# A change to a kernel

A Trainium2 kernel in raw Bass for eight cores. Each change is traced through the code before it is run; then its result is given, and at the end why.

## The inputs

From the reference program:

~~~python
D_MODEL = 1024
BATCH = 4
SEQ = 8192
DEPTH = 1
CHUNK = 64
MIX_WIDTH = D_MODEL
CONV_WIDTH = MIX_WIDTH // 2
CONV_GROUPS = 8
CONV_K = 3
GMLP_WIDTH = MIX_WIDTH - CONV_WIDTH
GMLP_HEADS = 8
GMLP_HEAD_DIM = GMLP_WIDTH // GMLP_HEADS
GMLP_BLOCK = 128
D_FF = 4 * D_MODEL
IN_PROJ = 3 * CONV_WIDTH + 2 * GMLP_WIDTH
EPS = 1e-6
kernel_name = "hybrid_conv_gmlp_parallel_block"
def setup_inputs(seed: int = 0) -> dict:
    key = jax.random.key(seed)
    ks = jax.random.split(key, 16)
    f32 = jnp.float32
    nrm = lambda k, shape, scale: (jax.random.normal(k, shape, f32) * scale)
    return {
        "x": jax.random.normal(ks[0], (BATCH, SEQ, D_MODEL), f32),
        "norm1_g": 1.0 + nrm(ks[1], (DEPTH, D_MODEL), 0.02),
        "w_in": nrm(ks[2], (DEPTH, D_MODEL, IN_PROJ), D_MODEL ** -0.5),
        "conv_w": nrm(ks[3], (DEPTH, CONV_WIDTH, CONV_K), CONV_K ** -0.5),
        "gmlp_ln_g": 1.0 + nrm(ks[4], (DEPTH, GMLP_WIDTH), 0.02),
        "gmlp_ln_b": nrm(ks[5], (DEPTH, GMLP_WIDTH), 0.02),
        "gmlp_ws": nrm(ks[6], (DEPTH, GMLP_HEADS, GMLP_BLOCK, GMLP_BLOCK), GMLP_BLOCK ** -0.5),
        "gmlp_bs": 1.0 + nrm(ks[7], (DEPTH, GMLP_HEADS, GMLP_BLOCK), 0.02),
        "out_norm_conv_g": 1.0 + nrm(ks[8], (DEPTH, CONV_WIDTH), 0.02),
        "out_norm_gmlp_g": 1.0 + nrm(ks[9], (DEPTH, GMLP_WIDTH), 0.02),
        "w_out": nrm(ks[10], (DEPTH, MIX_WIDTH, D_MODEL), MIX_WIDTH ** -0.5),
        "norm2_g": 1.0 + nrm(ks[11], (DEPTH, D_MODEL), 0.02),
        "w_up": nrm(ks[12], (DEPTH, D_MODEL, D_FF), D_MODEL ** -0.5),
        "w_down": nrm(ks[13], (DEPTH, D_FF, D_MODEL), D_FF ** -0.5),
        "final_g": 1.0 + nrm(ks[14], (D_MODEL,), 0.02),
    }
~~~

## The kernel

This version passes the check below. Parts that the changes do not touch are left out, as marked.

~~~python
import contextlib
import itertools
import numpy as np
import concourse.bass as bass
import concourse.mybir as mybir
from concourse.bass_utils import run_bass_kernel_spmd
F32 = mybir.dt.float32
BF16 = mybir.dt.bfloat16
ALU = mybir.AluOpType
AF = mybir.ActivationFunctionType
NCORES = 8
D = 1024
# ... lines 13 to 15 left out
MT = 512
NMT = TOK // MT
NGRP = NMT // 2
# ... lines 19 to 26 left out
        self.e = e
        self.had = {}
    def wait_ge(self, sem, value):
        if value > self.had.get(id(sem), 0):
            self.e.wait_ge(sem, value)
            self.had[id(sem)] = value
def step(work, n=1):
# ... lines 34 to 46 stand in the diff
        out[key] = (i, ad, n)
        ad += n - 1
    return out
def root_counts():
    order = []
# ... lines 52 to 59 stand in the diff
FAST = {(g, p) for g in range(NGRP) for p in range(3)}
FASTU = {(g, p) for g in range(NGRP) for p in (1, 2)}
MATS = ("B11", "B21", "T1", "T2", "T3", "B22", "T4")
PRODUCT = {"B11": "P1", "B21": "P2", "B22": "P3", "T4": "P4", "T1": "P5", "T2": "P6", "T3": "P7"}
T_ORDER = ("T1", "T3", "T2", "T4")
T_PIECES = (("", 0), ("u", 1), ("", 1), ("u", 2), ("", 2))
UNITS = 16
def ring_plan():
    place, held, count, at, old = {}, {}, [0] * UNITS, 0, [None] * UNITS
    for g in range(NGRP):
        names = [("V", 2), ("X", 2), ("CB", 4), ("U", 2), ("O", 4)]
        for p in range(4):
            names += [(("u" + m, p), 1) for m in MATS] if (g, p) in FASTU else [(("up", p), 4)]
            names += [((m, p), 1) for m in MATS] if (g, p) in FAST else [(("dn", p), 4)]
        for name, n in names:
            by_unit = g > 0 or name not in ("V", "X", "CB", "U") and name[0].lstrip("u") not in ("T1", "T3", "T4")
            units = []
            for i in range(n):
                u = (at + i) % UNITS
                count[u] += by_unit
                units.append((u, count[u]))
# ... lines 81 to 85 left out
def build_program():
# ... lines 87 to 103 left out
    ROOTS = root_counts()
    U = {}
    es = contextlib.ExitStack()
    with es:
        def sb(name, shape, dt):
            return es.enter_context(nc.sbuf_tensor(name, shape, dt))
        def sem(name):
            return es.enter_context(nc.semaphore(name))
        X = [sb(f"X{i}", [128, 8, MT], F32) for i in range(3)]
# ... lines 113 to 116 left out
        RS = [sb(f"RS{i}", [128, MT], F32) for i in range(2)]
        RSF = [sb(f"RSF{i}", [128, MT], F32) for i in range(2)]
# ... lines 119 to 138 left out
        LNR = sb("LNR", [128, 4], F32)
# ... lines 140 to 150 left out
        WSF = [RSF[i][:, :].rearrange("p (h i) -> p h i", h=4) for i in range(2)]
# ... lines 152 to 166 left out
        s_wq = {(n, j): sem(f"wq_landed_{n}{j}") for n in ("X", "CB", "U") for j in range(4 if n == "CB" else 2)}
# ... lines 168 to 178 left out
        s_sq = sem("squares")
# ... lines 180 to 186 left out
        s_vh = sem("v_normed")
        s_hh = sem("halo_normed")
        s_hr = sem("halo_rstd")
        s_hq = sem("halo_squared")
        s_ch = sem("halo_c")
        s_tap = sem("conv_tap")
# ... lines 193 to 198 stand in the diff
        s_tx = sem("tail_added")
        s_ts = sem("tail_squared")
        s_tf = sem("tail_scaled")
        s_dv = sem("dve_own")
        s_ac = sem("act_own")
        def pcol(base, k):
# ... lines 205 to 223 left out
        def at_value(m, p, fc):
            plain = [(h, pp) for h in range(NGRP) for pp in range(4) if (h, pp) not in FASTU]
            return 8 * plain.index((m // 2, p)) + fc + 1
        def root_unused(q, i):
            for (k, m), j in ROOTS.items():
                if j == i - 2 and k == "fn":
                    q.wait_ge(s_fn, 8 * m + 8)
                elif j == i - 2 and k[0] == "y":
                    q.wait_ge(s_yn[m % 2], yn_value(m, k[1], 3))
        def width(name):
            return 1024 if name in ("CB", "O") or name[0] in ("up", "dn") else 512
# ... lines 235 to 239 left out
        SM_PLAIN = (("S3", 0), ("S3", 1), ("S1", 0), ("S2", 0), ("S4", 0), ("S1", 1), ("S2", 1), ("S4", 1))
        SM_FAST = (("S1", 0), ("S2", 0), ("S3", 0), ("S4", 0), ("S1", 1), ("S2", 1), ("S3", 1), ("S4", 1))
        def sm_count(g, p, name, h):
            order = SM_FAST if (g, p) in FASTU else SM_PLAIN
            return 8 * sorted(FAST).index((g, p)) + order.index((name, h)) + 1
# ... lines 245 to 254 left out
        def last_read(g, name):
# ... lines 256 to 260 left out
            if name[0] in ("up", "dn"):
                return (name[0], b, name[1], 7)
            up = "u" if name[0][0] == "u" else ""
            return (up + PRODUCT[name[0].lstrip("u")], g, name[1], 3)
# ... lines 265 to 272 left out
        def _(e):
# ... lines 274 to 311 left out
            def stat(key, m):
                i, ad, n = SUMS[key, m]
                ps, done = take((key, m), SB)
                q.wait_ge(s_ad, ad + n - 1)
                ones = ONESE if n == 4 else ONESD
                e.matmul(ps[:, :], lhsT=ones[:, :], rhs=SSUM[i % 2][:, :], start=True, stop=True).then_inc(done, 1)
            def stat_le(m):
# ... lines 319 to 321 left out
                else:
                    src = SSUM[SUMS["n1", m][0] % 2]
# ... lines 324 to 338 left out
            def v_tile(m, ts, between=None):
                g, hm = m // 2, m % 2
                for t in ts:
                    if between:
                        between(t)
                    ps, done = take(("v", m, t))
                    for k in range(8):
                        wait_ht(m, False, k)
                        if g > 0:
                            wait_w(g, "V", k)
                        ins = e.matmul(ps[:, :], lhsT=HT[:, hm, k, t * 128:(t + 1) * 128], rhs=weight(g, "V", k, 0, 512),
                                       start=k == 0, stop=k == 7)
                    ins.then_inc(done, 1)
# ... lines 352 to 404 left out
            def out_proj(m, stats, early=0):
                split = []
                for dc in range(early):
                    split.append(take(("out", m, dc)))
                    out_part(m, dc, range(0, 4), *split[dc])
                for dc in range(8):
                    if dc in stats:
                        stats[dc]()
                    if dc < early:
                        out_part(m, dc, range(4, 8), *split[dc])
                    else:
                        out_part(m, dc, range(8), *take(("out", m, dc)))
            def up(m, p, stats=()):
                hm = m % 2
                for fc in range(8):
                    if fc in stats:
                        stats[fc]()
                    ps, done = take(("up", m, p, fc))
                    for k in range(8):
                        wait_w(m // 2, ("up", p), k)
                        wait_ht(m, True, k)
                        ins = e.matmul(ps[:, :], lhsT=weight(m // 2, ("up", p), k, fc * 128),
                                       rhs=HT[:, hm, k, :], start=k == 0, stop=k == 7)
                    ins.then_inc(done, 1)
            def down(m, p, close=False, stats=()):
                hm = m % 2
                def part(dc, ks, ps, done):
                    q.wait_ge(s_at[hm], at_value(m, p, ks[-1]))
                    project(ps[:, :], done, m // 2, ("dn", p), dc * 128, lambda k: ATY[:, hm * 8 + k, :], ks)
                two = []
                if close:
                    two = [take(("dn", m, p, dc)) for dc in range(2)]
                    for ks in (range(0, 6), range(6, 8)):
                        for dc in range(2):
                            part(dc, ks, *two[dc])
                for dc in range(len(two), 8):
                    if dc in stats:
                        stats[dc]()
                    part(dc, range(8), *take(("dn", m, p, dc)))
            def product(up, g, p, step, mat, j, rhs, ready, bank=None):
                ps, done = take((up + step, g, p, j), bank)
                for k in range(4):
                    ready(k)
                    wait_w(g, (up + mat, p), k)
                    ins = e.matmul(ps[:, :], lhsT=weight(g, (up + mat, p), k, 128 * j), rhs=rhs(k),
                                   start=bank is None and k == 0, stop=k == 3, skip_group_check=True)
                ins.then_inc(done, 1)
            def fast_up(g, p, stats=()):
                def scaled(h, lo):
                    return lambda k: q.wait_ge(s_hs[h], 8 * g + lo + k + 1)
                def summed(name):
                    return lambda k: q.wait_ge(s_us, us_count(g, name, k // 2))
                def s_rhs(name):
                    return lambda k: us(name, k // 2)[:, k % 2, :]
                def at(step, j):
                    return U["u" + step, g, p, j][0]
                for u, pair in enumerate(((0, 1), (2, 3))):
                    for j in pair:
                        product("u", g, p, "P1", "B11", j, lambda k: HT[:, 0, k, :], scaled(0, 0))
                        product("u", g, p, "P2", "B21", j, lambda k: HT[:, 0, 4 + k, :], scaled(0, 4))
                    for j in pair:
                        product("u", g, p, "P6", "T2", j, s_rhs("S2"), summed("S2"), at("P1", j))
                    if u in stats:
                        stats[u]()
                    for j in pair:
                        product("u", g, p, "P5", "T1", j, s_rhs("S1"), summed("S1"))
                        product("u", g, p, "P7", "T3", j, s_rhs("S3"), summed("S3"), at("P1", j))
                    for j in pair:
                        product("u", g, p, "P4", "T4", j, lambda k: HT[:, 1, 4 + k, :], scaled(1, 4), at("P1", j))
                        product("u", g, p, "P3", "B22", j, s_rhs("S4"), summed("S4"), at("P5", j))
            def fast_down(g, p):
                a, b = 2 * g, 2 * g + 1
                def acts(quad):
                    def ready(k):
                        if (g, p) in FASTU:
                            q.wait_ge(s_c[quad], quad_base(g, p) + k + 1)
                        else:
                            q.wait_ge(s_at[quad[0] == "2"], at_value((a, b)[quad[0] == "2"], p, k + 4 * (quad[1] == "2")))
                    return ready
                def summed(name):
                    return lambda k: q.wait_ge(s_sm, sm_count(g, p, name, k // 2))
                def at(step, j):
                    return U[step, g, p, j][0]
                for pair in ((0, 1), (2, 3)):
                    for j in pair:
                        product("", g, p, "P1", "B11", j, lambda k: ATY[:, k, :], acts("11"))
                    for j in pair:
                        product("", g, p, "P2", "B21", j, lambda k: ATY[:, 4 + k, :], acts("12"))
                    for j in pair:
                        product("", g, p, "P5", "T1", j, lambda k: SM[:, k, :], summed("S1"))
                        product("", g, p, "P6", "T2", j, lambda k: SM[:, 4 + k, :], summed("S2"), at("P1", j))
                    for j in pair:
                        product("", g, p, "P7", "T3", j, lambda k: SM[:, 8 + k, :], summed("S3"), at("P1", j))
                        product("", g, p, "P3", "B22", j, lambda k: SM[:, 12 + k, :], summed("S4"), at("P5", j))
                    for j in pair:
                        product("", g, p, "P4", "T4", j, lambda k: ATY[:, 12 + k, :], acts("22"), at("P1", j))
            q.wait_ge(s_cst, 1)
            warm(120, SB)
            ss = take(("n1", 0), SB)
# ... lines 504 to 533 left out
            v_tile(1, (3,))
            ss = take(("n1", 1), SB)
# ... lines 536 to 558 left out
            stat("ya", 0)
            conv_part(1, 2, "C")
            conv_part(1, 3, "C")
            stat("yb", 0)
            conv_part(1, 2, "B")
            conv_part(1, 3, "B")
            for c in range(4):
                su(1, c)
            for g in range(NGRP):
# ... lines 568 to 574 stand in the diff
                    for c in range(4):
                        if c == 1:
                            stat("n1", b)
                        if c == 3:
                            stat_le(b)
                        su(a, c)
                    v_tile(b, range(4), lambda t: stat("ya", a) if t == 2 else None)
                    for c in range(4):
                        for which in "CXB":
                            conv_part(b, c, which)
                            if c == 0 and which == "C":
                                stat("yb", a)
                    for c in range(4):
                        su(b, c)
                if g == 0:
# ... lines 590 to 600 stand in the diff
                up(a, 3)
                if last:
                    down(a, 3, close=True)
                else:
                    down(a, 3, close=True, stats={3: lambda: stat("n1", a + 2), 6: lambda: stat_le(a + 2)})
                up(b, 3, {2: lambda: stat("fn", a)})
                if not last:
                    down(b, 3, close=True)
            b = NMT - 1
            for hf in range(2):
                lo = hf * HM
                def tail_part(dc, ks, ps, done):
                    q.wait_ge(s_at[1], at_value(b, 3, ks[-1]))
                    project(ps[:, 0:HM], done, NGRP - 1, ("dn", 3), dc * 128, lambda k: ATY[:, 8 + k, lo:lo + HM], ks)
# ... lines 615 to 637 left out
        def _(e):
# ... lines 639 to 648 left out
            def read_before(key):
                b, n = U[key]
                q.wait_ge(free[b], n)
            def adds(key, m):
                i, ad, n = SUMS[key, m]
                acc = SACC[i % 2]
                for c in range(1, n):
                    j = ad + c - 1
                    if c == 1:
                        q.wait_ge(s_sf, i + 1)
                    q.wait_ge(s_sq, j + 1)
                    if c > 1:
                        q.wait_ge(s_ad, j)
                    if c < n - 1:
                        dst = acc
                    else:
                        dst = SSUM[i % 2]
                        before = [k for k, v in SUMS.items() if v[0] == i - 2]
                        for k in before:
                            b, u = U[("le", k[1]) if k[0] == "n1" else k]
                            q.wait_ge(full[b], u)
                        if i < 2:
                            b, u = U["le", i]
                            q.wait_ge(full[b], u)
                    e.tensor_tensor(out=dst[:, :], in0=acc[:, :], in1=SQF[j % 2][:, :], op=ALU.add).then_inc(s_ad, 1)
                    yield
            def y_root(m, which):
                ps, done = landed(("y" + which, m))
                r = RS[ROOTS["y" + which, m] % 2]
                root_unused(q, ROOTS["y" + which, m])
                e.scalar_tensor_tensor(out=r[:, :], in0=MS[m % 2][:, :], scalar=EPS, in1=ps[:, :], op0=ALU.mult,
                                       op1=ALU.add).then_inc(done, 1)
            def y_scale(m, which):
                src = ybuf(m, which)
                gb, eb = (GCONV, 0) if which == "a" else (GGM, 4)
                i = ROOTS["y" + which, m]
                for c in range(4):
                    q.wait_ge(s_rs, i + 1)
                    e.scalar_tensor_tensor(out=ATY[:, (m % 2) * 8 + eb + c, :], in0=src[:, c, :], scalar=pcol(gb, c),
# ... lines 688 to 698 stand in the diff
                v = ps[:, 0:4 * HW].rearrange("p (t j) -> p t j", t=4)
                if m > 1:
                    q.wait_ge(s_lnm, 2 * (m - 2) + 2)
                e.tensor_scalar(out=LNE[:, m % 2, :], in0=v[:, :, 0], scalar1=8.0 * EPS if m < 2 else EPS,
                                scalar2=EPS * EPS, op0=ALU.mult, op1=ALU.add).then_inc(done, 1)
            def v_variance_sums(m, u):
                ts = slice(2 * u, 2 * u + 2)
                q.wait_ge(s_lns, 8 * (m - 2) + 4 * u + 4)
                q.wait_ge(s_lnb, 2 * m - 2 + u + 1)
                w = mark(e.tensor_scalar(out=LNM[:, ts, 0], in0=LNS[:, 0, ts], scalar1=1.0 / 512.0, scalar2=None,
                                         op0=ALU.mult))
                q.wait_ge(s_dv, w)
                w = mark(e.tensor_tensor(out=LNS[:, 2, ts], in0=LNM[:, ts, 0], in1=LNM[:, ts, 0], op=ALU.mult))
                q.wait_ge(s_dv, w)
                mark(e.scalar_tensor_tensor(out=LNM[:, ts, 1], in0=LNS[:, 1, ts], scalar=1.0 / 512.0,
                                            in1=LNS[:, 2, ts], op0=ALU.mult, op1=ALU.subtract))
            def v_variance(m, u):
                ts = slice(2 * u, 2 * u + 2)
                q.wait_ge(s_dv, own[0])
                read_before(("le", m))
                e.tensor_tensor(out=LNM[:, ts, 1], in0=LNM[:, ts, 1], in1=LNE[:, m % 2, ts],
                                op=ALU.add).then_inc(s_lnm, 1)
            def v_bias(m, u):
                ts = slice(2 * u, 2 * u + 2)
                q.wait_ge(s_lnr, 2 * m + u + 1)
                e.scalar_tensor_tensor(out=LNB[:, ts], in0=LNM[:, ts, 0], scalar=-1.0, in1=LNR[:, ts], op0=ALU.mult,
                                       op1=ALU.mult).then_inc(s_lnb, 1)
# ... lines 726 to 741 left out
            def take_rl():
                i = rl[0]
                rl[0] = (i + 1) % 4
                if i in rl_read:
                    read_before(rl_read[i])
                return i
            def conv_c(m, c):
# ... lines 749 to 752 left out
                e.tensor_tensor(out=RL[i][:, :], in0=ps[:, :], in1=R2[m % 2][:, :], op=ALU.mult).then_inc(done, 1)
                return i
            def conv_x(m, c, i):
# ... lines 756 to 761 left out
                read_before(("C", m, c))
                e.tensor_tensor(out=zb[:, 2:2 + MT], in0=ps[:, :], in1=RL[i][:, :], op=ALU.mult).then_inc(done, 1)
                return z
            def conv_join(m, c, z):
# ... lines 766 to 769 left out
                read_before(("X", m, c))
                tail_of[c] = mark(e.tensor_copy(out=ZT[:, c, :], in_=zb[:, MT:MT + 2]))
                return w
            def conv_tap(m, c, z, t, w):
# ... lines 774 to 776 left out
                w = mark(e.scalar_tensor_tensor(out=y[:, c, :], in0=zb[:, t:t + MT], scalar=pcol(CW, 3 * c + t),
                                                in1=y[:, c, :], op0=ALU.mult, op1=ALU.add))
                if t == 0:
                    z_read.append(w)
# ... lines 781 to 783 left out
            def conv_b(m, c, w):
# ... lines 785 to 787 left out
                e.tensor_tensor(out=y[:, c, :], in0=ps[:, :], in1=y[:, c, :], op=ALU.mult).then_inc(done, 1)
# ... lines 789 to 807 left out
            def conv_pair(m, cs, work=(), n=0):
                ii = [conv_c(m, c) for c in cs]
                zz = [conv_x(m, c, i) for c, i in zip(cs, ii)]
                if m == 0:
# ... lines 812 to 815 left out
                    e.tensor_tensor(out=ZH[:, 2 * hc:2 * hc + 2, :], in0=v[:, :, HW:2 * HW], in1=CH[:, 2 * hc:2 * hc + 2, :],
                                    op=ALU.mult).then_inc(done, 1)
                    read_before(("hz", hc))
# ... lines 819 to 826 left out
            def su(m, c, work=(), n=0):
# ... lines 828 to 832 left out
                e.scalar_tensor_tensor(out=RL[i][:, :].rearrange("p (t i) -> p t i", t=4),
                                       in0=ps[:, :].rearrange("p (t i) -> p t i", t=4), scalar=pcol(GLN, c), in1=bias,
                                       op0=ALU.mult, op1=ALU.add).then_inc(done, 1)
                step(work, n and 1)
                ps, done = landed(("U", m, c))
                read_before(("S", m, c))
                e.tensor_tensor(out=y[:, c, :], in0=ps[:, :], in1=RL[i][:, :], op=ALU.mult).then_inc(done, 1)
                step(work, n - 1 if n else 0)
            added = {}
            def add_x(key, m, dc):
                ps, done = landed(key)
                if (m, dc) in added:
                    read_before(added[m, dc])
                added[m, dc] = key
                e.tensor_tensor(out=X[m % 3][:, dc, :], in0=ps[:, :], in1=X[m % 3][:, dc, :], op=ALU.add).then_inc(done, 1)
            def out_proj(m, work, n):
                for dc in range(8):
                    add_x(("out", m, dc), m, dc)
                    step(work, n)
            ups = [0]
            rl_last = {}
            def up(m, p, work=(), skip=0, ns=(1,) * 8):
                hm = m % 2
                for fc in range(8):
                    i = ups[0] % 4
                    ups[0] += 1
                    for sem_, value in rl_last.get(i, ()):
                        q.wait_ge(sem_, value)
                    if i in rl_read:
                        read_before(rl_read.pop(i))
                    ps, done = landed(("up", m, p, fc))
                    if p == 0:
                        q.wait_ge(s_rsf, m + 1)
                        e.scalar_tensor_tensor(out=RL[i][:, :], in0=ps[:, :], scalar=0.0, in1=RSF[hm][:, :], op0=ALU.max,
                                               op1=ALU.mult).then_inc(done, 1)
                    else:
                        e.tensor_scalar(out=RL[i][:, :], in0=ps[:, :], scalar1=0.0, scalar2=None,
                                        op0=ALU.max).then_inc(done, 1)
                    rl_last[i] = ((s_at[hm], at_value(m, p, fc)),)
                    if fc >= skip:
                        step(work, ns[fc])
            def scale_ht(m):
                hm, g = m % 2, m // 2
                for k in range(8):
                    q.wait_ge(s_rsf, m + 1)
                    landed(("up", m, 0, 7) if hm == 0 else ("U", m, 3))
                    read_before(("out", m, k))
                    e.scalar_tensor_tensor(out=HT[:, hm, k, :], in0=X[m % 3][:, k, :], scalar=pcol(G2, k),
                                           in1=RSF[hm][:, :], op0=ALU.mult, op1=ALU.mult).then_inc(s_hs[hm], 1)
                    yield
            def sum_ht(g, what):
                for name, h in what:
# ... lines 885 to 888 left out
                    landed(("up", 2 * g, 0, 7))
# ... lines 890 to 902 left out
            def fast_up(g, p, work=(), n=0):
                base = quad_base(g, p)
                def add(key, part, home, j):
                    ps, done = landed((key, g, p, j))
                    read_before((part, g, p, j))
                    e.tensor_tensor(out=home[:, :], in0=ps[:, :], in1=home[:, :], op=ALU.add).then_inc(done, 1)
                def finish(key, quad, home, j):
                    read_before((key, g, p, j))
                    bank, v = U["P4", g, p - 1, 3]
                    q.wait_ge(full[bank], v)
                    e.scalar_tensor_tensor(out=ATY[:, j + 4 * (quad == "12"), :], in0=home[:, :], scalar=0.0,
                                           in1=home[:, :], op0=ALU.max, op1=ALU.mult).then_inc(s_c[quad], 1)
                for u, pair in enumerate(((0, 1), (2, 3))):
# ... lines 916 to 921 left out
                    for j in pair:
                        add("uP5", "uP7", RSF[j % 2], j)
# ... lines 924 to 958 left out
            def sum_weights(up, p):
                def at(m):
                    u, n = PLACE[0, (up + m, p)][0]
                    if m in ("B11", "B21", "B22", "T2"):
                        q.wait_ge(s_un[u], 16 * n)
                    return RING[:, u, :]
                for m in T_ORDER:
                    name = (up + m, p)
                    was = HELD[0, name, 0]
                    if m != "T2" and was:
                        bank, n = U[last_read(*was)]
                        q.wait_ge(full[bank], n)
                        if is_sum(was[1]):
                            q.wait_ge(s_tsd[t_piece(was[1])], 64)
                    left, right = {"T1": ("T2", "B11"), "T3": ("B22", "T2"), "T2": ("B22", "T1"), "T4": ("B21", "T2")}[m]
                    in0, in1 = at(left), at(right)
                    if m in ("T2", "T4"):
                        q.wait_ge(s_tm, t_made(name) - 1)
                    out = RING[:, PLACE[0, name][0][0], :]
                    e.tensor_tensor(out=out, in0=in0, in1=in1, op=ALU.subtract).then_inc(s_tm, 1)
                    yield
            def acts_behind(g, ts):
                work = itertools.chain(scale_ht(2 * g), sum_ht(g, US_ORDER))
# ... lines 982 to 995 left out
            def fast_down(g, p, work=(), n=0):
                a, b = 2 * g, 2 * g + 1
                late = SM_FAST[4:8] if (g, p) in FASTU else SM_PLAIN[5:8]
                for u, pair in enumerate(((0, 1), (2, 3))):
                    for j in pair:
                        add_x(("P1", g, p, j), a, j)
                    if u == 0:
# ... lines 1003 to 1019 stand in the diff
                    if dc >= skip:
                        step(work)
            e.memset(ONESD[:, :], 1.0 / D)
            e.memset(ONESE[:, :], 1.0 / 512.0)
            e.memset(ONE1[:, :], 1.0)
            e.memset(EPST[:, :], EPS).then_inc(s_cst, 1)
# ... lines 1026 to 1029 left out
            def gain(m, k):
                q.wait_ge(s_x[m][k // 2], 16)
                e.tensor_scalar(out=HT[:, m, k, :], in0=X[m][:, k, :], scalar1=pcol(G1, k), scalar2=None,
                                op0=ALU.mult).then_inc(s_htd, 1)
# ... lines 1034 to 1063 left out
            def halo(k):
                q.wait_ge(s_hr, 1)
                e.scalar_tensor_tensor(out=HH[:, k, :], in0=XH[:, k, :], scalar=pcol(G1, k), in1=RSH, op0=ALU.mult,
                                       op1=ALU.mult).then_inc(s_hh, 1)
# ... lines 1068 to 1086 left out
            ya0 = adds("ya", 0)
# ... lines 1088 to 1096 left out
            for c in range(4):
                ps, done = landed(("bias",))
                ins = e.scalar_tensor_tensor(out=BIAS[:, c, :], in0=ps[:, 128 * c:128 * (c + 1)], scalar=pcol(BLN, c),
                                             in1=BIAS[:, c, :], op0=ALU.mult, op1=ALU.add)
# ... lines 1101 to 1105 left out
            read_before(("bias",))
# ... lines 1107 to 1111 left out
            yb0 = adds("yb", 0)
# ... lines 1113 to 1115 left out
            early = itertools.chain(y_scale(0, "a"), y_scale(0, "b"))
# ... lines 1117 to 1131 left out
            for g in range(NGRP):
                a, b = 2 * g, 2 * g + 1
                last = g == NGRP - 1
                if g > 0:
                    work = itertools.chain(adds("n1", b), adds("ya", a), adds("yb", a))
# ... lines 1137 to 1160 left out
                    work = itertools.chain(adds("ya", b), adds("yb", b))
# ... lines 1162 to 1169 left out
                if g == 0:
                    work = iter(())
# ... lines 1172 to 1178 left out
                work = y_scale(b, "a")
                step(work, 1)
                add_x(("out", a, 4), a, 4)
                step(work, 1)
                y_root(b, "b")
                add_x(("out", a, 5), a, 5)
                step(work, 2)
# ... lines 1186 to 1202 stand in the diff
                up(a, 3, work, 1)
                work = adds("fn", a)
                down(a, 3, work, 2)
                if not last:
# ... lines 1207 to 1213 stand in the diff
                ps, done = landed(("tl", hf, dc))
                read_before(added[b, dc])
                e.tensor_tensor(out=X[b % 3][:, dc, lo:hi], in0=ps[:, 0:HM], in1=X[b % 3][:, dc, lo:hi],
                                op=ALU.add).then_inc(done, 1)
            def tail_scale(hf, ks):
                lo, hi = hf * HM, (hf + 1) * HM
                for k in ks:
                    q.wait_ge(s_rs, ROOTS["t", hf] + 1)
                    read_before(("tl", hf, k))
                    e.scalar_tensor_tensor(out=X[b % 3][:, k, lo:hi], in0=X[b % 3][:, k, lo:hi], scalar=pcol(GF, k),
                                           in1=RS[ROOTS["t", hf] % 2][:, 0:HM], op0=ALU.mult, op1=ALU.mult).then_inc(s_tf, 1)
# ... lines 1225 to 1235 left out
        def _(e):
# ... lines 1237 to 1246 left out
            def read_before(key):
                b, n = U[key]
                q.wait_ge(free[b], n)
            def squares(key, m, src, made):
                i, ad, n = SUMS[key, m]
                for c in range(n):
                    made(c)
                    if c == 0:
                        dst = SACC[i % 2]
                        before = [v for v in SUMS.values() if v[0] == i - 2]
                        for v in before:
                            q.wait_ge(s_ad, v[1] + v[2] - 1)
                        done = s_sf
                    else:
                        j = ad + c - 1
                        dst = SQF[j % 2]
                        if j > 1:
                            q.wait_ge(s_ad, j - 1)
                        done = s_sq
                    e.activation(out=dst[:, :], in_=src[:, c, :], func=AF.Square).then_inc(done, 1)
                    yield
            def y_squares(m, which):
                return squares("y" + which, m, ybuf(m, which),
                               lambda c: read_before(("B" if which == "a" else "U", m, c)))
            def x_landed(m):
                return lambda c: q.wait_ge(s_x[m % 3][c // 2], x_value(m))
            def n1_root(m):
                hm = m % 2
                ps, done = landed(("n1", m))
                w = mark(e.activation(out=R2[hm][:, :], in_=ps[:, :], func=AF.Ln, bias=EPST[:, :], scale=1.0))
                if m < 2:
                    e.activation(out=SSUM[m][:, :], in_=ps[:, :], func=AF.Identity).then_inc(s_ss, 1)
                e.activation(out=MS[hm][:, :], in_=ps[:, :], func=AF.Identity, bias=EPST[:, :], scale=1.0).then_inc(done, 1)
                q.wait_ge(s_ac, w)
                e.activation(out=R2[hm][:, :], in_=R2[hm][:, :], func=AF.Exp, scale=-1.0).then_inc(s_r2, 1)
            def y_root(m, which):
                r = RS[ROOTS["y" + which, m] % 2]
                read_before(("y" + which, m))
                w = mark(e.activation(out=r[:, :], in_=r[:, :], func=AF.Ln))
# ... lines 1286 to 1300 stand in the diff
                e.activation(out=r[:, :], in_=r[:, :], func=AF.Exp, scale=-0.5).then_inc(s_rsf, 1)
            def gain(m, base, k):
                e.activation(out=HT[:, m % 2, k, :], in_=X[m % 3][:, k, :], func=AF.Identity,
                             scale=pcol(base, k)).then_inc(s_hta[m % 2], 1)
            def gains1(m):
                for k in range(8):
                    q.wait_ge(s_x[m % 3][k // 2], x_value(m))
                    landed(("up", m - 2, 3, 7))
                    gain(m, G1, k)
                    yield
            def gains2(m):
                for k in range(8):
                    landed(("U", m, 3))
                    read_before(("out", m, k))
                    gain(m, G2, k)
                    yield
            def v_root(m, u):
# ... lines 1318 to 1321 left out
                e.activation(out=LNR[:, ts], in_=LNR[:, ts], func=AF.Exp, scale=-0.5).then_inc(s_lnr, 1)
            def v_norm(m, t):
# ... lines 1324 to 1327 left out
                ins = e.activation(out=vhat(m)[:, t, :], in_=ps[:, :], func=AF.Identity, bias=LNB[:, t:t + 1],
                                   scale=LNR[:, t:t + 1])
# ... lines 1330 to 1343 left out
            def tap(m, c):
                read_before(("X", m, c))
                if m > 1:
                    q.wait_ge(s_yn[(m - 1) % 2], yn_value(m - 1, "a", c))
                e.activation(out=ybuf(m, "a")[:, c, :], in_=Z[zs[0] % 2][:, 2:2 + MT], func=AF.Identity,
                             scale=pcol(CW, 3 * c + 2)).then_inc(s_tap, 1)
# ... lines 1350 to 1352 left out
            def relu2(m, p, work=(), n=0, roots=None):
                hm = m % 2
                for fc in range(8):
# ... lines 1356 to 1359 left out
                    read_before(("up", m, p, fc))
                    if (m // 2, p - 1) in FAST:
                        landed(("P4", m // 2, p - 1, 3))
                    elif p > 0:
                        landed(("dn", m, p - 1, 7))
# ... lines 1365 to 1373 left out
            def relu2_own(m, p):
                hm = m % 2
                for fc in range(8):
                    i = ups[0] % 4
                    ups[0] += 1
                    ps, done = landed(("up", m, p, fc))
# ... lines 1380 to 1382 left out
                    read_before(("up", m, p, fc))
                    e.activation(out=ATY[:, hm * 8 + fc, :], in_=RL[i][:, :], func=AF.Square).then_inc(s_at[hm], 1)
                    last_read_of["RL", i] = (s_at[hm], at_value(m, p, fc))
            def fast_up(g, p, root=None):
# ... lines 1387 to 1400 left out
                def u3(j):
                    q.wait_ge(s_hs[j % 2], 8 * g + 8)
                    unread(("RSF", j % 2))
                    copy("uP7", RSF[j % 2], j)
                def c22(j):
                    read_before(("uP5", g, p, j))
                    w = mark(e.activation(out=RSF[j % 2][:, :], in_=RSF[j % 2][:, :], func=AF.Relu))
                    landed(("P4", g, p - 1, 3))
                    q.wait_ge(s_ac, w)
                    e.activation(out=ATY[:, 12 + j, :], in_=RSF[j % 2][:, :], func=AF.Square).then_inc(s_c["22"], 1)
                    last_read_of["RSF", j % 2] = (s_c["22"], base + j + 1)
                def c21(j):
# ... lines 1413 to 1415 left out
                    read_before(("uP4", g, p, j))
# ... lines 1417 to 1422 left out
                if root:
                    root()
# ... lines 1425 to 1445 left out
            def sq_pe(m, c):
                if m == 1:
                    if c < 7:
                        q.wait_ge(s_sp, c + 1)
                    else:
                        landed(("n1", 0))
# ... lines 1452 to 1469 left out
            e.activation(out=RSH, in_=ps[:, 0:HW], func=AF.Ln, bias=EPST[:, :], scale=1.0).then_inc(done, 1)
            read_before(("hn",))
            e.activation(out=RSH, in_=RSH, func=AF.Exp, scale=-0.5).then_inc(s_hr, 1)
# ... lines 1473 to 1499 left out
            def y_sq_pe(which, c):
                read_before(("B" if which == "a" else "U", 1, c))
                if which == "a":
                    landed(("S", 0, 3))
                else:
                    landed(("ya", 1))
# ... lines 1506 to 1516 left out
            for g in range(NGRP):
                a, b = 2 * g, 2 * g + 1
                last = g == NGRP - 1
                if g > 0:
                    w1 = gains1(b)
                    w2 = squares("n1", b, X[b % 3], x_landed(b))
# ... lines 1523 to 1526 left out
                    v_norm(a, 0)
                    v_norm(a, 1)
                    v_sums(a, 3)
                    step(w1, 2)
                    v_root(a, 1)
                    step(w2, 2)
# ... lines 1533 to 1538 stand in the diff
                    tap(a, 1)
                    step(w2, 2)
                    step(w1, 4)
                    step(w2, 2)
                    tap(a, 2)
                    ya, yb = y_squares(a, "a"), y_squares(a, "b")
                    step(ya, 2)
                    tap(a, 3)
                    step(ya, 1)
                    n1_root(b)
                    step(ya, 1)
                    step(yb, 2)
                    v_sums(b, 0)
                    step(yb, 1)
                    v_sums(b, 1)
                    step(yb, 1)
# ... lines 1555 to 1566 left out
                    ya, yb = y_squares(b, "a"), y_squares(b, "b")
                    step(ya, 1)
                    tap(b, 1)
                    tap(b, 2)
                    step(ya, 1)
                    tap(b, 3)
                    step(ya, 2)
                    step(yb, 4)
# ... lines 1575 to 1587 left out
                w2 = squares("n2", a, X[a % 3], lambda c: read_before(("out", a, c)))
                step(w2, 2)
                step(w1, 4)
                step(w2, 6)
                step(w1, 4)
                w2 = squares("n2", b, X[b % 3], lambda c: read_before(("out", b, c)))
                step(w2, 1)
                n2_root(a)
# ... lines 1596 to 1604 stand in the diff
                    w2 = squares("n1", a + 2, X[(a + 2) % 3], x_landed(a + 2))
                relu2(a, 3, w2, 2)
                w1 = gains1(a + 2) if not last else iter(())
                w2 = squares("fn", a, X[a % 3], lambda c: read_before(("dn", a, 3, c)))
                for c in range(8):
                    step(w2, 1)
                    step(w1, 1)
# ... lines 1612 to 1617 stand in the diff
                    read_before(("tl", hf, dc))
                    e.activation(out=VS[hf][:, dc, :], in_=X[b % 3][:, dc, hf * HM:(hf + 1) * HM],
                                 func=AF.Square).then_inc(s_ts, 1)
            def tail_root(hf):
                i = ROOTS["t", hf]
                root_unused(q, i)
                ps, done = landed(("ts", hf))
                e.activation(out=RS[i % 2][:, 0:HM], in_=ps[:, 0:HM], func=AF.Ln, bias=EPST[:, :], scale=1.0).then_inc(done, 1)
                read_before(("ts", hf))
                e.activation(out=RS[i % 2][:, 0:HM], in_=RS[i % 2][:, 0:HM], func=AF.Exp, scale=-0.5).then_inc(s_rs, 1)
# ... lines 1628 to 1633 left out
        def _(e):
# ... lines 1635 to 1656 left out
            def mats(g, p, up):
                for m in MATS:
                    name = (up + m, p)
# ... lines 1660 to 1663 left out
                    if m[0] == "B" or g == 0:
                        at = m if m != "T2" else "B12"
                        r0, c0 = 512 * (at[1] == "2"), 512 * (at[2] == "2")
                        if up:
# ... lines 1668 to 1680 left out
            for g in range(NGRP):
# ... lines 1682 to 1687 left out
                for p in range(4):
                    if (g, p) in FASTU:
                        mats(g, p, "u")
                    else:
                        piece(g, ("up", p), cut(w_up[:, 1024 * p:1024 * (p + 1)]))
                    if (g, p) in FAST:
                        mats(g, p, "")
                    else:
                        piece(g, ("dn", p), cut(w_down[1024 * p:1024 * (p + 1), :]))
        @block.sync
        def _(e):
# ... lines 1699 to 1706 left out
            def store_t(i):
                up, p = T_PIECES[i]
                for m in T_ORDER:
                    t = int(m[1]) - 1
                    q.wait_ge(s_tm, t_made((up + m, p)))
                    e.dma_start(out=tsum[i, :, 2048 * t:2048 * (t + 1)],
                                in_=RING[:, PLACE[0, (up + m, p)][0][0], :]).then_inc(s_tsd[i], 16)
            def store_x(m):
                dst = oT[m].rearrange("p (k t) -> p k t", k=8)
                for j in range(4):
                    q.wait_ge(s_fn, 8 * m + 2 * j + 2)
# ... lines 1718 to 1729 left out
            for g in range(NGRP):
                a, b = 2 * g, 2 * g + 1
                last = g == NGRP - 1
# ... lines 1733 to 1737 left out
                if not last:
# ... lines 1739 to 1748 left out
                if not last:
# ... lines 1750 to 1765 left out
def _host_inputs(inp):
# ... lines 1767 to 1794 left out
    for c in range(NCORES):
# ... lines 1796 to 1804 left out
        maps.append(m)
# ... lines 1806 to 1818 left out
~~~

## The check

Each version is built for the chip and then run in the instruction-level simulator with its race detector on. The run must end, and the outputs must be finite and agree with the reference within bounds. A version can fail by a data race, a semaphore race, a deadlock, NaN or inf, wrong values, a read of memory that it has not written, or a refusal by the build. The simulator fills memory that was never written with NaN and refuses most reads of bytes that still belong to an earlier tile. The race detector takes semaphore waits and drains, with what follows from them, as order. Queue order serves between TensorE's matmuls and transposes, except in the row-tile case below; on another engine it does not order a compute instruction's write after an earlier compute instruction's read, whatever the distance. It also counts as data races, when nothing orders them, two engines on one PSUM bank and 32-partition quadrant, reads included; two matmuls from different row tiles of one tiling mode into one bank and quadrant; and two Pool instructions in which different Q7 cores both read or both write the same 16 partitions, the cores being counted from each operand's start partition. A wait on an engine's compute instruction covers its earlier compute instructions. Most reads of SBUF or PSUM bytes last written under another tensor's name are refused, padding included.

## Change 1, to the kernel above

~~~diff
--- before.py
+++ after.py
@@ -34,13 +34,15 @@
     for _ in itertools.islice(work, n):
         pass
 def sum_counts():
-    order = [("ya", 0), ("yb", 0), ("n2", 0), ("n2", 1), ("n1", 2), ("fn", 0)]
+    order = [("ya", 0), ("yb", 0), ("n2", 0), ("n2", 1), ("n1", 2), ("fn", 0), ("fn", 1)]
     for g in range(1, NGRP):
         a, b = 2 * g, 2 * g + 1
-        order += [("n1", b), ("ya", a), ("yb", a), ("ya", b), ("yb", b), ("n2", a), ("n2", b), ("fn", a - 1)]
+        order += [("n1", b), ("ya", a), ("yb", a), ("ya", b), ("yb", b), ("n2", a), ("n2", b)]
         if g < NGRP - 1:
             order.append(("n1", a + 2))
         order.append(("fn", a))
+        if g < NGRP - 1:
+            order.append(("fn", b))
     out, ad = {}, 0
     for i, key in enumerate(order):
         n = 4 if key[0][0] == "y" else 8
@@ -52,8 +54,6 @@
     for g in range(NGRP):
         a, b = 2 * g, 2 * g + 1
         order += [("ya", a), ("yb", a), ("ya", b), ("yb", b)]
-        if g > 0:
-            order.append(("fn", a - 1))
         order.append(("fn", a))
     order += [("t", 0), ("t", 1)]
     return {key: i for i, key in enumerate(order)}
@@ -193,6 +193,7 @@
         s_wsr = sem("spatial_ready")
         s_rs = sem("root_done")
         s_rsf = sem("root2_done")
+        s_rfn = sem("root_fn_done")
         s_yn = [sem(f"yn_done{h}") for h in range(2)]
         s_at = [sem(f"at_done{h}") for h in range(2)]
         s_fn = sem("final_scaled")
@@ -568,7 +569,7 @@
                 a, b = 2 * g, 2 * g + 1
                 last = g == NGRP - 1
                 if g > 0:
-                    v_tile(a, range(4))
+                    v_tile(a, range(4), lambda t: stat("fn", a - 1) if t == 2 else None)
                     for c in range(4):
                         for which in "CXB":
                             conv_part(a, c, which)
@@ -590,11 +591,11 @@
                     out_proj(a, {1: lambda: y_stat_pe(b, "a"), 5: lambda: y_stat_pe(b, "b")}, 4)
                 else:
                     out_proj(a, {2: lambda: stat("ya", b), 5: lambda: stat("yb", b)})
-                out_proj(b, {4: lambda: stat("n2", a)}, 6)
-                up(a, 0, {2: lambda: stat("n2", b)})
+                out_proj(b, {6: lambda: stat("n2", a)}, 6)
+                up(a, 0, {4: lambda: stat("n2", b)})
                 up(b, 0)
                 fast_down(g, 0)
-                fast_up(g, 1, {0: lambda: stat("fn", a - 1)} if g > 0 else {})
+                fast_up(g, 1)
                 fast_down(g, 1)
                 fast_up(g, 2)
                 fast_down(g, 2)
@@ -688,11 +689,16 @@
                                            in1=RS[i % 2][:, :], op0=ALU.mult, op1=ALU.mult).then_inc(s_yn[m % 2], 1)
                     yield
             def final_scale(m):
-                i = ROOTS["fn", m]
                 for k in range(8):
-                    q.wait_ge(s_rs, i + 1)
+                    if m % 2 == 0:
+                        i = ROOTS["fn", m]
+                        q.wait_ge(s_rs, i + 1)
+                        root = RS[i % 2]
+                    else:
+                        q.wait_ge(s_rfn, m // 2 + 1)
+                        root = RSF[1]
                     e.scalar_tensor_tensor(out=X[m % 3][:, k, :], in0=X[m % 3][:, k, :], scalar=pcol(GF, k),
-                                           in1=RS[i % 2][:, :], op0=ALU.mult, op1=ALU.mult).then_inc(s_fn, 1)
+                                           in1=root[:, :], op0=ALU.mult, op1=ALU.mult).then_inc(s_fn, 1)
                     yield
             def ln_eps(m):
                 ps, done = landed(("le", m))
@@ -1003,17 +1009,18 @@
                         sum_acts(g, p, late)
                     for j in pair:
                         add_x(("P2", g, p, j), a, j)
-                        step(work, n)
+                        step(work, n * u)
                     for j in pair:
                         add_x(("P5", g, p, j), b, 4 + j)
                         add_x(("P6", g, p, j), a, 4 + j)
-                        step(work, n)
+                        step(work, n * u)
                     for j in pair:
                         add_x(("P7", g, p, j), b, 4 + j)
                         add_x(("P3", g, p, j), a, 4 + j)
-                        step(work, n)
+                        step(work, n * u)
                     for j in pair:
                         add_x(("P4", g, p, j), b, j)
+                        step(work, n)
             def down(m, p, work=(), skip=0):
                 for dc in range(8):
                     add_x(("dn", m, p, dc), m, dc)
@@ -1186,17 +1193,18 @@
                 add_x(("out", a, 6), a, 6)
                 add_x(("out", a, 7), a, 7)
                 step(y_scale(b, "b"), 4)
+                none = iter(())
                 work = itertools.chain(adds("n2", a), adds("n2", b))
+                step(final_scale(a - 1) if g > 0 else none, 8)
                 step(work, 4)
                 for dc in range(8):
                     add_x(("out", b, dc), b, dc)
                     step(work, (1, 1, 1, 0, 0, 1, 1, 1)[dc])
-                none = iter(())
-                up(a, 0, itertools.chain(work, scale_ht(b)), 0, (2, 2, 0, 2, 2, 2, 2, 0))
+                up(a, 0, itertools.chain(work, scale_ht(b)), 0, (1, 1, 1, 1, 0, 3, 3, 3))
                 left = acts_behind(g, sum_weights("", 0) if g == 0 else none)
-                fast_down(g, 0, itertools.chain(left, sum_weights("u", 1) if g == 0 else adds("fn", a - 1)), 1)
+                fast_down(g, 0, itertools.chain(left, sum_weights("u", 1) if g == 0 else none), 1)
                 fast_up(g, 1, sum_weights("", 1) if g == 0 else none, 1)
-                fast_down(g, 1, sum_weights("u", 2) if g == 0 else final_scale(a - 1), 1)
+                fast_down(g, 1, sum_weights("u", 2) if g == 0 else none, 1)
                 fast_up(g, 2, sum_weights("", 2) if g == 0 else none, 1)
                 fast_down(g, 2)
                 work = adds("n1", a + 2) if not last else iter(())
@@ -1207,7 +1215,9 @@
                     ln_eps(a + 2)
                 up(b, 3, itertools.chain(work, final_scale(a)), 0, (1, 0, 0, 2, 1, 1, 2, 2))
                 if not last:
-                    down(b, 3)
+                    work = adds("fn", b)
+                    down(b, 3, work, 2)
+                    step(work, 7)
             b = NMT - 1
             def tail_add(hf, dc):
                 lo, hi = hf * HM, (hf + 1) * HM
@@ -1286,15 +1296,22 @@
                 q.wait_ge(s_ac, w)
                 e.activation(out=r[:, :], in_=r[:, :], func=AF.Exp, scale=-0.5).then_inc(s_rs, 1)
             def fn_root(m):
-                i = ROOTS["fn", m]
-                r = RS[i % 2]
-                root_unused(q, i)
+                if m % 2 == 0:
+                    i = ROOTS["fn", m]
+                    r = RS[i % 2]
+                    root_unused(q, i)
+                    ready = s_rs
+                else:
+                    r = RSF[1]
+                    ready = s_rfn
                 ps, done = landed(("fn", m))
                 e.activation(out=r[:, :], in_=ps[:, :], func=AF.Ln, bias=EPST[:, :], scale=1.0).then_inc(done, 1)
                 read_before(("fn", m))
-                e.activation(out=r[:, :], in_=r[:, :], func=AF.Exp, scale=-0.5).then_inc(s_rs, 1)
+                e.activation(out=r[:, :], in_=r[:, :], func=AF.Exp, scale=-0.5).then_inc(ready, 1)
             def n2_root(m):
                 r = RSF[m % 2]
+                if m % 2 == 1 and m > 2:
+                    q.wait_ge(s_fn, 8 * (m - 2) + 8)
                 ps, done = landed(("n2", m))
                 e.activation(out=r[:, :], in_=ps[:, :], func=AF.Ln, bias=EPST[:, :], scale=1.0).then_inc(done, 1)
                 read_before(("n2", m))
@@ -1533,6 +1550,7 @@
                     v_norm(a, 2)
                     v_norm(a, 3)
                     v_done()
+                    fn_root(a - 1)
                     tap(a, 0)
                     step(w2, 2)
                     step(w1, 2)
@@ -1596,9 +1614,7 @@
                 step(w2, 7)
                 relu2(a, 0, roots={2: lambda: n2_root(b)})
                 relu2_own(b, 0)
-                if g > 0:
-                    step(squares("fn", a - 1, X[(a - 1) % 3], lambda c: read_before(("dn", a - 1, 3, c))), 8)
-                fast_up(g, 1, (lambda: fn_root(a - 1)) if g > 0 else None)
+                fast_up(g, 1)
                 fast_up(g, 2)
                 w2 = iter(())
                 if not last:
@@ -1612,6 +1628,8 @@
                     if c == 2 and not last:
                         n1_root(a + 2)
                 relu2(b, 3, roots={2: lambda: fn_root(a)})
+                if not last:
+                    step(squares("fn", b, X[b % 3], lambda c: read_before(("dn", b, 3, c))), 8)
             b = NMT - 1
             def tail_squares(hf, dcs):
                 for dc in dcs:
~~~

### Trace

1. Hunks in order.
- `sum_counts`: `("fn", b)` follows `("fn", a)` for each non-last group; the old `("fn", a - 1)` slot goes. This moves the SSUM, SACC and SQF parities.
- `root_counts`: odd `fn` leaves the RS rotation.
- New semaphore `s_rfn`.
- PE: `stat("fn", a - 1)` moves from `fast_up(g, 1)` into `v_tile(a)` at t == 2. `stat("n2", a)` moves from dc 4 to 6, `stat("n2", b)` from fc 2 to 4.
- DVE `final_scale`: odd m reads RSF[1] after `s_rfn`.
- DVE `fast_down`: step counts become `n * u`, plus a step after P4.
- DVE group body: `final_scale(a - 1)` runs before the n2 adds; `ns` changes; fn adds leave `fast_down(g, 0)`.
- DVE group end: `adds("fn", b)` runs beside `down(b, 3)`.
- ACT `fn_root` and `n2_root`: RSF[1], `s_rfn`, a new `s_fn` wait.
- ACT body: `fn_root(a - 1)` after `v_done()`; fn squares of b at group end.

2. Sum order. For NGRP > 2 the list is ya0, yb0, n2 0, n2 1, n1 2, fn 0, fn 1 (i = 6), n1 3 (7), ya 2 (8), and so on. ACT issues squares n1 a+2, fn a, fn b, then n1 b of the next group. DVE adds follow the same order. SQF and SACC indices come from `ad` and `i`, so both engines agree.
- fn 1 writes SSUM[0] after its i-2 entry, n1 2, whose `le` is awaited; PE issues that in `down(a, 3)` at dc 6.
- ya 2 writes SSUM[0] after `full` of `("fn", 1)`, the new stat. The buffer is guarded on both sides.

3. Can the fn adds beside `down(b, 3)` stall? `adds` with n = 8 yields 7 times. Steps run at dc 2 to 7, six of them, then `step(work, 7)` takes the rest. At dc 2 the add c = 1 needs squares 0 and 1, which need adds 0 and 1 of `dn`, already done. At dc 7 the add c = 6 needs square 6. The last, c = 7, runs after dc 7. Each square c > 2 waits `s_ad` at j - 1, an add already issued. ACT reaches these squares after `relu2(b, 3)`, whose `fn_root(a)` depends on PE's stat in `up(b, 3)`. No cycle.

4. The moved fn stat. PE's `stat("fn", a - 1)` waits only `s_ad`, finished by DVE at the previous group's end, and the SB bank, last freed by `fn_root(a)`. It stands between v tiles 1 and 2. ACT's `v_norm(a, 2)` and `(a, 3)` need tiles after it, and `fn_root(a - 1)` comes after those. The next printed SB use, `stat("n1", b)`, needs that root's Ln, which precedes `n1_root(b)` on ACT. The PE and ACT orders match.

5. RS rotation. Per group the indices are 5g to 5g+4: ya a, yb a, ya b, yb b, fn a. `s_rs` is raised by ACT in that order, while odd roots use `s_rfn`. yb of the next a has i-2 = fn a, so `root_unused` waits `s_fn >= 8a + 8`; `final_scale(a)` finishes in `up(b, 3)`, where one remaining add plus eight scales equals the nine steps of `ns`. t1 has i-2 = last fn a, which is also met. The `s_rfn` value is m // 2 + 1: 1 for m = 1, 2 for m = 3, one per odd root.

6. Is RSF[1] free when `fn_root(a - 1)` writes it? Its prior printed users are in `fast_up(g - 1, 2)`: DVE's `uP5` adds, and ACT's `u3` and `c22`.
- DVE side: the stat landed behind `s_ad` increments issued after those instructions, and a wait covers earlier ones.
- ACT side: queue order alone does not order its own write after its read. However, `c22` increments `s_c["22"]`, PE waits on it in `fast_down(g - 1, 2)` P4 before the stat, and ACT waits for the stat. That chain orders the read before the Ln.
- The Exp rereads r behind `read_before(("fn", m))`.
RSF uses in left-out lines cannot be excluded, but none shows.

7. The next writer is `n2_root(b)`, with wait `s_fn >= 8(b-2)+8`, and b-2 = a-1. Increments run in m order 0, 1, 2, so the value means `final_scale(a - 1)` is complete. DVE issues that scale before any n2 add and it needs only `s_rfn`; no loop. For b = 1 the wait is skipped and no fn root has used RSF[1].

8. `final_scale(a - 1)` writes X[(a-1)%3]. The `s_rfn` chain passes through ACT's squares, which waited for DVE's down adds, so both the reads and the earlier writes are ordered. It runs earlier than before, and `store_x` still waits on `s_fn`; x of a+2 reuses that slot later. For the last group a-1 is still present in SUMS, because group last-1 adds its `fn b`.

9. n2 timing. DVE does four n2 a adds, then three at dc 0 to 2, total 7. At dc 5 it starts n2 b: c = 1 needs ACT's second square, issued after `n2_root(a)`, which needs PE's stat at dc 6. Does PE need DVE's dc 5 step to get there? Six banks are taken early, dc 0 to 5 finish with `s_yn` complete, and `stats[6]()` runs before the next take. So PE arrives without it.
In `up(a, 0)` the remaining four n2 b adds run at fc 0 to 3, PE's stat stands before fc 4, and ACT's `n2_root(b)` stands at fc 2 of `relu2`. DVE's fc 4 and fc 5 wait for relu2 of fc 0 and fc 1 only. `scale_ht(b)` starts after fc 5 with 3+3+3 = 9 steps for 8 items. PE passes the stat without needing fc 4 consumed. The order closes.

10. `fast_down` steps: formerly 12, now u = 0 gives 2 and u = 1 gives 8, total 10. Could work be dropped? `sum_weights` yields 4. The passing version had to finish `left` plus 7 fn adds in 12 for g > 0, so left was at most 5 there, and 5 fits in 10. For g = 0, left plus 4 must fit; the body of `acts_behind` is left out, and only a leftover above 6 would overflow. The same `scale_ht` and `sum_ht` list suggests at most 5. Later stepping does not hurt the consumers, since these sums serve the following `fast_up`; `sum_acts(late)` stays where it was.

11. Operands: RSF[1] is [128, 512] F32 in SBUF, the same shape and dtype as RS. One semaphore is added, no buffer.

12. Weighing: no step led to a cycle or an unordered pair. The riskiest access is RSF[1] shared by `fn_root` and `n2_root`, closed by `q.wait_ge(s_fn, 8 * (m - 2) + 8)` and by the `s_c["22"]` chain. The residue is the unseen leftover count at g = 0 in step 10 and any hidden RSF use. The forecast is a pass.

Verdict before the run: it passes the check (chance of passing: 83 in 100).

### Result

The version passed the check.

## Why change 1 passed

A near version deadlocked:

~~~text
DeadlockException: Deadlock detected!
simulate(): machine quiescent with 5 timeline(s) still parked — deadlock:
  Core 0: ACT waits for DVE, DVE waits for ACT.
  Core 0: ACT is stuck at I-12882 (EventSemaphore, just before kernel.py:1315): final_scaled (Sem220) is 8 and must be >= 16. DVE I-9691 (TensorScalarPtr, kernel.py:700) would add 1, but comes 146 instructions after I-9545, where DVE is stuck; 47 more instructions would add to it.
[cut]
~~~

From that version to this one:

~~~diff
--- before.py
+++ after.py
@@ -1194,14 +1194,15 @@
                 add_x(("out", a, 7), a, 7)
                 step(y_scale(b, "b"), 4)
+                none = iter(())
                 work = itertools.chain(adds("n2", a), adds("n2", b))
+                step(final_scale(a - 1) if g > 0 else none, 8)
                 step(work, 4)
                 for dc in range(8):
                     add_x(("out", b, dc), b, dc)
                     step(work, (1, 1, 1, 0, 0, 1, 1, 1)[dc])
-                none = iter(())
                 up(a, 0, itertools.chain(work, scale_ht(b)), 0, (1, 1, 1, 1, 0, 3, 3, 3))
                 left = acts_behind(g, sum_weights("", 0) if g == 0 else none)
                 fast_down(g, 0, itertools.chain(left, sum_weights("u", 1) if g == 0 else none), 1)
-                fast_up(g, 1, sum_weights("", 1) if g == 0 else final_scale(a - 1), 1 if g == 0 else 2)
+                fast_up(g, 1, sum_weights("", 1) if g == 0 else none, 1)
                 fast_down(g, 1, sum_weights("u", 2) if g == 0 else none, 1)
                 fast_up(g, 2, sum_weights("", 2) if g == 0 else none, 1)
~~~

The riskiest addition is the wait that protects RSF[1], which `fn_root(a - 1)` and `n2_root(b)` now share: `q.wait_ge(s_fn, 8 * (m - 2) + 8)`. It makes ACT wait for all eight `final_scale(a - 1)` operations on DVE, so they must not stand behind DVE work that itself needs `n2_root(b)`.

`step(final_scale(a - 1) if g > 0 else none, 8)` ensures this. It runs before the n2 adds and `up(a, 0)`, and its own wait is `s_rfn`, raised by `fn_root(a - 1)` early in the group.

The near version stepped those scales in `fast_up(g, 1)`, after `up(a, 0)`. Its message shows ACT parked with `final_scaled` at 8, needing 16. For m = 3 the wait is 8·1 + 8 = 16, and the 8 are `final_scale(0)`. The missing increment is 146 instructions past the stuck DVE instruction. DVE could not get past `up(a, 0)`: from fc 5 its steps run `scale_ht(b)`, which waits `s_rsf` at m + 1, raised by that same `n2_root(b)`. The message does not name DVE's wait. The rule comes from the code and the message: each engine runs its queue in order, so a wait must not depend on an instruction queued behind its own dependents.

On a chip. No chip run of this version is shown, and a pass in the simulator leaves that open.

The trace in hindsight. The forecast was right. Step 7 decided it: "DVE issues that scale before any n2 add and it needs only `s_rfn`; no loop", exactly the placement that the near version lacked. Step 9 rightly placed `scale_ht(b)` after the n2 adds: 4 + 3 make the seven of n2 a, 3 + 4 those of n2 b, then nine steps for eight items. A label in step 4 is wrong: "last freed by `fn_root(a)`" means the previous group's a, which in the numbering of `stat("fn", a - 1)` is `fn_root(a - 2)`; the argument stands.

Step 10 rested on the left-out body of `acts_behind`, step 6 on left-out RSF uses (which `home` goes to `finish` is not printed), and step 9 partly on the left-out `out_part`. The pass settles, for the simulator, the leftover count at g = 0 and the hidden RSF doubt.

To carry over. When a buffer becomes shared and its next writer gains a wait on another engine's reads, check that those reads are queued before everything on their engine that needs that writer's result.
